# A change to a kernel

A Trainium2 kernel in raw Bass. Each change is traced through the code before it is run; then its result is given, and at the end why.

## The inputs

From the reference program:

~~~python
D_MODEL = 1024
BATCH = 1
SEQ = 1024
DEPTH = 1
DEC_BATCH = 1
DEC_SEQ = 64
PAST_LEN = 512
CHUNK = 64
Q_BLOCK = 128
D_LRU = 1024
N_LRU_HEADS = 8
LRU_HEAD = D_LRU // N_LRU_HEADS
CONV_W = 4
LRU_C = 8.0
N_HEADS = 8
N_KV_HEADS = 2
HEAD_DIM = 128
GROUP = N_HEADS // N_KV_HEADS
D_ATT = N_HEADS * HEAD_DIM
KV_DIM = N_KV_HEADS * HEAD_DIM
N_IDX_HEADS = 8
IDX_DIM = 64
TOPK_MAX = 256
D_MIX = D_LRU + D_ATT
IN_SPLITS = (D_LRU, D_LRU, D_ATT, KV_DIM, KV_DIM, D_ATT, N_IDX_HEADS * IDX_DIM, IDX_DIM, N_IDX_HEADS)
IN_OFFSETS = (1024, 2048, 3072, 3328, 3584, 4608, 5120, 5184)
D_IN = 5192
EPS = 1e-6
kernel_name = "hybrid_rglru_dsa_stream_step"
_drawn_inputs = setup_inputs
def setup_inputs(seed: int = 0) -> dict:
    key = jax.random.key(seed)
    ks = jax.random.split(key, 24)
    f32 = jnp.float32
    nrm = lambda k, s, sc: jax.random.normal(k, s, f32) * sc
    u = jax.random.uniform(ks[20], (DEPTH, D_LRU), f32, 0.9, 0.999)
    p = u ** (1.0 / LRU_C)
    lru_lambda = jnp.log(p) - jnp.log1p(-p)
    return {
        "x_prompt": nrm(ks[0], (BATCH, SEQ, D_MODEL), 1.0),
        "x_sample": nrm(ks[1], (DEC_BATCH, DEC_SEQ, D_MODEL), 1.0),
        "c_prompt": nrm(ks[2], (BATCH, D_MODEL), 1.0),
        "c_sample": nrm(ks[3], (DEC_BATCH, D_MODEL), 1.0),
        "cache_k": nrm(ks[4], (DEPTH, DEC_BATCH, PAST_LEN, N_KV_HEADS, HEAD_DIM), 1.0),
        "cache_v": nrm(ks[5], (DEPTH, DEC_BATCH, PAST_LEN, N_KV_HEADS, HEAD_DIM), 1.0),
        "cache_idx_k": nrm(ks[6], (DEPTH, DEC_BATCH, PAST_LEN, IDX_DIM), 1.0),
        "state_lru_h": nrm(ks[7], (DEPTH, DEC_BATCH, D_LRU), 0.5),
        "state_conv": nrm(ks[8], (DEPTH, DEC_BATCH, CONV_W - 1, D_LRU), 1.0),
        "w_mod": nrm(ks[9], (DEPTH, D_MODEL, 3 * D_MODEL), 0.5 * D_MODEL ** -0.5),
        "b_mod": nrm(ks[10], (DEPTH, 3 * D_MODEL), 0.02),
        "g_norm": 1.0 + nrm(ks[11], (DEPTH, D_MODEL), 0.02),
        "w_in": nrm(ks[12], (DEPTH, D_MODEL, D_IN), D_MODEL ** -0.5),
        "conv_w": nrm(ks[13], (DEPTH, CONV_W, D_LRU), CONV_W ** -0.5),
        "conv_b": nrm(ks[14], (DEPTH, D_LRU), 0.02),
        "w_r": nrm(ks[15], (DEPTH, N_LRU_HEADS, LRU_HEAD, LRU_HEAD), LRU_HEAD ** -0.5),
        "b_r": nrm(ks[16], (DEPTH, N_LRU_HEADS, LRU_HEAD), 0.02),
        "w_i": nrm(ks[17], (DEPTH, N_LRU_HEADS, LRU_HEAD, LRU_HEAD), LRU_HEAD ** -0.5),
        "b_i": nrm(ks[18], (DEPTH, N_LRU_HEADS, LRU_HEAD), 0.02),
        "lru_lambda": lru_lambda,
        "g_a": 1.0 + nrm(ks[19], (DEPTH, D_LRU), 0.02),
        "g_b": 1.0 + nrm(ks[21], (DEPTH, D_ATT), 0.02),
        "w_out": nrm(ks[22], (DEPTH, D_MIX, D_MODEL), D_MIX ** -0.5),
        "g_final": 1.0 + nrm(ks[23], (D_MODEL,), 0.02),
    }
def setup_inputs(seed=0):
    import zlib
    import numpy as np
    out = dict(_drawn_inputs(seed))
    spreads = {}
    factors = {'g_norm': 2.771, 'b_r': 8.0, 'b_i': 7.042, 'g_a': 8.0, 'g_b': 8.0, 'g_final': 2.902}
    for name, (base, spread) in spreads.items():
        noise = np.random.default_rng([zlib.crc32(name.encode()), seed]).standard_normal(out[name].shape)
        drawn = base * np.exp(spread * noise) if base else spread * noise
        out[name] = __import__('jax').numpy.asarray(drawn.astype(out[name].dtype))
    for name, factor in factors.items():
        out[name] = (out[name] * factor).astype(out[name].dtype)
    return out
~~~

## The kernel

This version passes the check below. Parts that the changes do not touch are left out, as marked.

~~~python
import concourse.bass as bass
import concourse.mybir as mybir
import numpy as np
from concourse.alu_op_type import AluOpType as ALU
F32 = mybir.dt.float32
F32R = mybir.dt.float32r
BF16 = mybir.dt.bfloat16
ACT = mybir.ActivationFunctionType
AX = mybir.AxisListType
P = 128
D = 1024
KT = D // P
T_PROMPT = 1024
T_SAMPLE = 64
S0 = T_PROMPT + 4
TP = S0 + T_SAMPLE
# ... lines 17 to 21 left out
NH, NKV, GROUP = 8, 2, 4
# ... lines 23 to 30 left out
NT = 9
# ... lines 32 to 38 left out
def tile_at(i):
    return (i * P, P) if i < NT - 1 else (S0, T_SAMPLE)
def keys_of(i):
    return (0, P * (i + 1)) if i < NT - 1 else (T_PROMPT, PAST + T_SAMPLE)
def pieces_of(i):
    n = keys_of(i)[1]
# ... lines 45 to 51 left out
def bias_at(i):
    return sum(P * (t + 1) for t in range(min(i, NT - 1)))
SCORES = score_at(NT - 1) + PAST + T_SAMPLE
# ... lines 55 to 77 stand in the diff
SHARED_ROUNDS = TOPK_S // 8
Q_ROUNDS = 13
TOPK_ROUNDS = TOPK_P // 8
def build(nc, a):
    def sem(name):
        return nc.alloc_semaphore(name)
    base = (nc.sbuf_base + 31) // 32 * 32
    def at(name, shape, dt, off):
        return nc.alloc_sbuf_tensor_at(name, shape, dt, offset=off)
# ... lines 87 to 91 left out
    class Zone:
        def __init__(self, start):
            self.start = self.end = start
        def take(self, name, shape, dt):
            t = at(name, shape, dt, self.end)
            self.end += nbytes(shape, dt)
            assert self.end <= nc.sbuf_usable_end, (name, self.end)
            return t
    keep = Zone(base)
    ident = keep.take("ident", [P, P], F32)
    ones = keep.take("ones", [P, P], F32)
# ... lines 103 to 110 left out
    ssq = keep.take("ssq", [P, 3, NT], F32)
# ... lines 112 to 121 left out
    hsq = keep.take("hsq", [P, TP], F32)
    zone_scores = keep.end
# ... lines 124 to 159 left out
    mult = z.take("mult", [P, TP], F32)
# ... lines 161 to 167 left out
    zx = Zone(zone_x)
    k_hi = zx.take("k_hi", [P, NKV, NKEY], F32R)
    k_lo = zx.take("k_lo", [P, NKV, NKEY], F32R)
    v_hi = zx.take("v_hi", [P, 13, NKV * P], F32R)
    v_lo = zx.take("v_lo", [P, 13, NKV * P], F32R)
    bias = zx.take("bias", [P, BIASES], BF16)
    zone_kv = zx.end
    z = Zone(zone_kv)
    k_raw = z.take("k_raw", [P, NKV, NKEY], F32)
    v_raw = at("v_raw", [P, 13, NKV * P], F32, zone_kv)
    z = Zone(max(z.end, zone_kv + nbytes([P, 13, 256], F32)))
    cache_k_rows = z.take("cache_k_rows", [P, 4, NKV * P], F32)
    z = Zone(zone_kv)
    pt_hi = z.take("pt_hi", [P, 2, 512], F32R)
# ... lines 182 to 192 stand in the diff
    woa_lo = z.take("woa_lo", [P, KT, D], F32R)
    q_raw = z.take("q_raw", [P, NH, P], F32)
    small = z.take("small", [P, 4, 8], F32)
    wo_raw = at("wo_raw", [P, 2, D], F32, zone_w)
    z = Zone(zone_x)
    wob_hi = z.take("wob_hi", [P, KT, D], F32R)
    wob_lo = z.take("wob_lo", [P, KT, D], F32R)
    x_res = z.take("x_res", [P, 2, D], F32)
    y_fin = z.take("y_fin", [P, 2, D], F32)
    z = Zone(zone_s)
    y_raw = z.take("y_raw", [P, 2, KT, P], F32)
    z = Zone(zone_wsplit)
    y_hi = z.take("y_hi", [P, 2, KT, P], F32R)
    y_lo = z.take("y_lo", [P, 2, KT, P], F32R)
    z = Zone(zone_scores)
    gate_rows = z.take("gate_rows", [P, 2, D], F32)
    gf_rows = z.take("gf_rows", [P, D], F32)
    acc = z.take("acc", [P, D], F32)
    ps = nc.alloc_psum_tensor("ps", [P, 8, 512], F32)
    q_s = nc.dram_tensor("q_scratch", [NH, P, TP], F32, kind="Internal").ap()
    k_s = nc.dram_tensor("k_scratch", [NKV, P, TP], F32, kind="Internal").ap()
    zb_s = nc.dram_tensor("zb_scratch", [NH, P, TP], F32, kind="Internal").ap()
    y_s = nc.dram_tensor("y_scratch", [2, KT, P, TP], F32, kind="Internal").ap()
# ... lines 216 to 218 left out
    def f32(ap):
        return ap.bitcast(F32)
# ... lines 221 to 290 left out
    ssa_ready = sem("ssa_ready")
# ... lines 292 to 298 left out
    k_hi_done = sem("k_hi_done")
    k_lo_done = sem("k_lo_done")
    v_in = sem("v_in")
# ... lines 302 to 317 stand in the diff
    mixed = sem("mixed")
    o_ready = sem("o_ready")
# ... lines 320 to 325 stand in the diff
    wo_hi_done = sem("wo_hi_done")
    wo_lo_done = sem("wo_lo_done")
# ... lines 328 to 342 left out
    def split3(k, w_part_hi, w_part_lo, x_hi, x_lo, out, first, last):
        nc.tensor.matmul(out, w_part_hi, x_hi, start=first, stop=False)
        nc.tensor.matmul(out, w_part_hi, x_lo, start=False, stop=False)
        return nc.tensor.matmul(out, w_part_lo, x_hi, start=False, stop=last)
    block = nc.Block()
    with block:
        @block.sync
        def _(sp):
# ... lines 351 to 389 left out
            sp.dma_start(a["ik_sample"].rearrange("l b t d -> (l b t) d"),
                         ikw_rows[0:T_SAMPLE, 8, 0:IDX]).then_inc(ik_out, 16)
            load_w(J_Q, QQ)
            load_w(J_Q + 1, QQ + P)
            def store_q(j, head, slot):
                sp.wait_ge(set_read, 3 * j + 3)
                sp.dma_start(q_s[bass.ds(head, 1)].rearrange("h p t -> (h p) t"), stage[:, slot, :]).then_inc(staged[slot], 16)
# ... lines 397 to 405 left out
            for m in range(4):
# ... lines 407 to 413 left out
                if m >= 1:
                    sp.wait_ge(kv_read, 3 * m)
                    sp.dma_start(kv_dst[m - 1][0], kv_rows[:, (m - 1) % 2, 0:8, :]).then_inc(kv_out[(m - 1) % 2], 16)
                    sp.dma_start(kv_dst[m - 1][1], kv_rows[0:T_SAMPLE, (m - 1) % 2, 8, :]).then_inc(kv_out[(m - 1) % 2], 16)
# ... lines 418 to 425 left out
            sp.dma_start(kv_dst[3][1], kv_rows[0:T_SAMPLE, 1, 8, :]).then_inc(kv_out[1], 16)
# ... lines 427 to 439 left out
            def store_zb(j, m, slot):
                sp.wait_ge(zb_scaled, m + 1)
                sp.dma_start(zb_s[bass.ds(m, 1)].rearrange("h p t -> (h p) t"), stage[:, slot, :]).then_inc(staged[slot], 16)
# ... lines 443 to 453 left out
            def load_values():
# ... lines 455 to 459 left out
                sp.dma_start(v_raw[0:T_SAMPLE, 12, :], a["v_sample"].rearrange(
# ... lines 461 to 468 left out
            for m in range(KT):
# ... lines 470 to 474 left out
                sp.dma_start(w_raw[:, slot, :, :], w_mod[:, :, 2 * D + P * m:2 * D + P * (m + 1)]).then_inc(w_landed[slot], 16)
# ... lines 476 to 481 left out
            def load_wo(k):
                if k < 2:
                    sp.wait_ge(gate_ready, KT)
                elif k < KT + 2:
                    sp.wait_ge(wo_lo_done, k - 1)
# ... lines 487 to 524 stand in the diff
            def load_y(e):
                t, half = e // 2, e % 2
                t0, rows_ = tile_at(t)
                if e >= 2:
                    sp.wait_ge(y_lo_done, e - 1)
                sp.dma_start(y_raw[:, e % 2, :, 0:rows_], y_s[half, :, :, t0:t0 + rows_].rearrange("k p t -> p k t")).then_inc(y_in[e % 2], 16)
            def load_x(t):
                rows_ = tile_at(t)[1]
# ... lines 533 to 535 left out
            def store_y(t):
                rows_ = tile_at(t)[1]
                sp.wait_ge(fin_done, t + 1)
# ... lines 539 to 545 stand in the diff
            load_x(0)
            load_x(1)
# ... lines 548 to 561 left out
        def _(pool):
            pool.memset(ident[:, :], 0.0).then_inc(const_zero, 1)
            pool.wait_ge(const_zero, 1)
            pool.affine_select(out=ident[:, :], in_=ident[:, :], compare_op=ALU.not_equal, fill=1.0, base=0,
                               pattern=[[-1, P]], channel_multiplier=1).then_inc(const_done, 1)
            pool.memset(ones[:, :], 1.0).then_inc(const_done, 1)
            pool.memset(x_t[:, :, T_PROMPT:S0], 0.0).then_inc(const_done, 1)
            pool.memset(hsq[:, :], 0.0).then_inc(hsq_step, 1)
# ... lines 570 to 581 left out
            def lru_step(i):
# ... lines 583 to 593 left out
                pool.tensor_tensor(hsq[:, :], hsq[:, :], mult[:, :], ALU.add).then_inc(hsq_step, 1)
            with pool.Fori(0, 8) as i:
                lru_step(i)
            def scale_zb(j, s, m, slot):
                pool.wait_ge(set_read, s * 3 + 3)
                pool.tensor_tensor(stage[:, slot, :], stage[:, slot, :],
                                   vec[:, bass.ds(m + V_GB, 1)].broadcast_to([P, TP]), ALU.mult).then_inc(zb_scaled, 1)
# ... lines 601 to 607 left out
            pool.tensor_tensor(k_lo[:, :, :], k_raw[:, :, :], f32(k_hi[:, :, :]), ALU.subtract).then_inc(k_lo_done, 1)
            pool.wait_ge(v_hi_done, 2)
# ... lines 610 to 639 stand in the diff
                pool.tensor_tensor(y_lo[:, e % 2, :, 0:rows_], y_raw[:, e % 2, :, 0:rows_],
                                   f32(y_hi[:, e % 2, :, 0:rows_]), ALU.subtract).then_inc(y_lo_done, 1)
        @block.scalar
        def _(act):
# ... lines 644 to 646 left out
            for i in range(NT):
                n = tile_at(i)[1]
# ... lines 649 to 651 left out
                nc.scalar.activation(stage[0:n, i % 2, 0:D], x_in[0:n, i, :], ACT.Square,
                                     accum_out=ssq[0:n, 0, i:i + 1]).then_inc(sq_done, 1)
# ... lines 654 to 661 left out
            for i in range(NT):
                t0, n = tile_at(i)
                act.wait_ge(xt_ready, i + 1)
                b = 2 * (i % 3)
                nc.scalar.activation(x_t[:, :, t0:t0 + n],
                                     ps[:, b:b + 2, :].rearrange("p b (k t) -> p (b k) t", t=P)[:, :, 0:n],
                                     ACT.Copy).then_inc(xt_read, 1)
            def split_w(slot, loads, s_before=None, width=P):
# ... lines 670 to 672 left out
                nc.scalar.activation(w_hi[:, slot, :, 0:width], w_raw[:, slot, :, 0:width], ACT.Copy).then_inc(w_hi_done, 1)
            split_w(0, 1, None, 72)
            split_w(1, 1)
            for k in range(KT):
                act.wait_ge(h_full, 2 * k + 2)
                nc.scalar.activation(h_hi[:, k, :], x_t[:, k, :], ACT.Copy).then_inc(h_hi_done, 1)
# ... lines 679 to 693 left out
            nc.scalar.activation(ikw_rows[:, 0:5, :], ps[:, 7, 0:360].rearrange("p (t w) -> p t w", w=72),
                                 ACT.Copy).then_inc(ik_read, 1)
            act.wait_ge(ik_t, 2)
            nc.scalar.activation(ikw_rows[:, 5:8, :], ps[:, 7, 0:216].rearrange("p (t w) -> p t w", w=72), ACT.Copy)
            nc.scalar.activation(ikw_rows[0:T_SAMPLE, 8, :], ps[0:T_SAMPLE, 7, 216:288], ACT.Copy).then_inc(ik_read, 1)
# ... lines 699 to 720 left out
            def read_rows(m):
# ... lines 722 to 728 left out
                nc.scalar.activation(kv_rows[:, slot, 0:4, :], ps[:, 6, :].rearrange("p (t w) -> p t w", w=P),
                                     ACT.Copy).then_inc(kv_read, 1)
                act.wait_ge(kv_t, 3 * m + 2)
                nc.scalar.activation(kv_rows[:, slot, 4:8, :], ps[:, 7, :].rearrange("p (t w) -> p t w", w=P),
                                     ACT.Copy).then_inc(kv_read, 1)
                act.wait_ge(kv_t, 3 * m + 3)
                nc.scalar.activation(kv_rows[0:T_SAMPLE, slot, 8, :], ps[0:T_SAMPLE, 6, 0:P], ACT.Copy).then_inc(kv_read, 1)
# ... lines 736 to 747 left out
            def lru_step(i):
# ... lines 749 to 752 left out
                nc.scalar.activation(cols[:, :].unsqueeze(2), vec[:, :].rearrange(
                    "p (v b) -> p v b", b=KT)[:, :, bass.ds(i, 1)], ACT.Copy).then_inc(cols_done, 1)
# ... lines 755 to 759 left out
                nc.scalar.activation(padded[:, S0:S0 + 3], cols[:, V_SC // 8:V_SC // 8 + 3],
                                     ACT.Copy).then_inc(pad_edge, 1)
# ... lines 762 to 766 left out
                nc.scalar.activation(gw_hi[:, :, :], gw_raw[:, :, :], ACT.Copy).then_inc(gw_hi_done, 1)
                act.wait_ge(taps, i * 3 + 4)
                nc.scalar.activation(conv_hi[:, :], conv[:, :], ACT.Copy).then_inc(conv_hi_done, 1)
# ... lines 770 to 779 left out
                nc.scalar.activation(mult[:, :], decay_t[:, :], ACT.Square).then_inc(decays, 1)
# ... lines 781 to 797 left out
            nc.scalar.activation(lasts_t[:, :], ps[0:64, 7, 0:P], ACT.Copy).then_inc(lasts_read, 1)
            act.wait_ge(k_in, 64)
            for g in range(NKV):
                act.wait_ge(ck_t, g + 1)
                nc.scalar.activation(k_raw[:, g, T_PROMPT:T_PROMPT + PAST], ps[:, 6 + g, :], ACT.Copy).then_inc(ck_read, 1)
            act.wait_ge(ck_read, 2)
            nc.scalar.activation(k_hi[:, :, :], k_raw[:, :, :], ACT.Copy).then_inc(k_hi_done, 1)
# ... lines 805 to 816 stand in the diff
            for kind, n in attention_order():
                if kind == "head":
                    i, g = PASSES[n // GROUP]
                    rows_, keys = tile_at(i)[1], keys_of(i)[1]
                    w = probs_of(n)[0:rows_, 0:keys]
# ... lines 822 to 834 stand in the diff
                    rows_, kr = tile_at(i)[1], key_tiles(i)[t][1]
                    act.wait_ge(turned, n + 1)
                    if n >= 2:
                        act.wait_ge(mixed, n - 1)
                    nc.scalar.activation(pt_hi[0:kr, n % 2, 0:GROUP * rows_], ps[0:kr, 4 + n % 2, 0:GROUP * rows_],
                                         ACT.Copy).then_inc(pt_hi_done, 1)
                elif kind == "out":
# ... lines 842 to 852 stand in the diff
            for b in range(2):
                act.wait_ge(grow_ready, b + 1)
                nc.scalar.activation(gate_rows[:, b, :].rearrange("p (c n) -> p c n", c=2), ps[:, 4 + 2 * b:6 + 2 * b, :],
                                     ACT.Copy).then_inc(grow_read, 1)
            def split_y(e):
                rows_ = tile_at(e // 2)[1]
# ... lines 859 to 861 left out
                nc.scalar.activation(y_hi[:, e % 2, :, 0:rows_], y_raw[:, e % 2, :, 0:rows_], ACT.Copy).then_inc(y_hi_done, 1)
            split_y(0)
            split_y(1)
            for t in range(NT):
                rows_ = tile_at(t)[1]
# ... lines 867 to 870 left out
                nc.scalar.activation(acc[0:rows_, :], y_fin[0:rows_, t % 2, :], ACT.Square,
                                     accum_out=ssq[0:rows_, 0, t:t + 1]).then_inc(fin_sq, 1)
# ... lines 873 to 875 left out
        def _(pe):
# ... lines 877 to 879 left out
            nc.tensor.transpose(ps[:, 7, 120:144], vrows[0:24, 1, :], ident[0:24, 0:24]).then_inc(vec_t, 1)
# ... lines 881 to 934 left out
            for i in range(NT):
                t0, n = tile_at(i)
# ... lines 937 to 948 left out
            for u, (i, h, p_) in enumerate(INDEX_UNITS):
                t0, rows_ = tile_at(i)
# ... lines 951 to 961 left out
            def turn_rows(m):
                slot = (J_K + m) % 2
                pe.wait_ge(set_read, 3 * (J_K + m) + 3)
                for part, tiles in enumerate((range(0, 4), range(4, 8), (8,))):
# ... lines 966 to 973 left out
                    for q, i in enumerate(tiles):
                        t0, n = tile_at(i)
# ... lines 976 to 1003 left out
            for i in range(NT):
                t0, n = tile_at(i)
                x = nc.tensor.matmul(ps[0:n, 6, 2 * i:2 * i + 2], hsq[:, t0:t0 + n], ones[:, 0:2], start=True, stop=True)
            x.then_inc(ssa_ready, 1)
            pe.wait_ge(lru, 56)
            nc.tensor.transpose(ps[0:64, 7, 0:P], lasts[:, :, :].rearrange("p v b -> p (v b)"), ident[:, :]).then_inc(lasts_ready, 1)
            pe.wait_ge(ck_in, 16)
            for g in range(NKV):
                pe.wait_ge(ssa_read if g == 0 else lasts_read, 1)
                for t in range(4):
                    x = nc.tensor.transpose(ps[:, 6 + g, P * t:P * (t + 1)], cache_k_rows[:, t, P * g:P * (g + 1)], ident[:, :])
                x.then_inc(ck_t, 1)
            pe.wait_ge(ck_read, 2)
            for m in range(KT):
# ... lines 1018 to 1020 left out
                    x = nc.tensor.matmul(ps[:, 7, 2 * m:2 * m + 2], w_raw[:, slot, k, :], silc[:, k, :],
                                         start=(k == 0), stop=(k == KT - 1))
# ... lines 1023 to 1038 stand in the diff
                if kind == "head":
                    p_ = n // GROUP
                    i, g = PASSES[p_]
# ... lines 1042 to 1049 stand in the diff
                        off, w = 512 * q, min(512, keys - 512 * q)
                        cols = slice(k0 + off, k0 + off + w)
                        x = split3(0, q_hi[:, h, 0:rows_], q_lo[:, h, 0:rows_], k_hi[:, g, cols], k_lo[:, g, cols],
                                   ps[0:rows_, 2 * (n % 2) + q, 0:w], True, True)
                    x.then_inc(qk_ready, 1)
                elif kind == "turn":
# ... lines 1056 to 1067 stand in the diff
                    i, g = PASSES[p_]
                    rows_ = tile_at(i)[1]
# ... lines 1070 to 1089 stand in the diff
                                         src[:, P * k:P * (k + 1)], start=True, stop=True)
                x.then_inc(grow_ready, 1)
            for e in range(2 * NT):
                t, half = e // 2, e % 2
                rows_ = tile_at(t)[1]
# ... lines 1095 to 1100 stand in the diff
                if e in (2, 3):
                    pe.wait_ge(grow_read, e - 1)
                if e >= 4:
                    pe.wait_ge(out_step, 4 * (t - 1))
                for k in range(KT):
                    for q in range(2):
                        cols = slice(512 * q, 512 * (q + 1))
# ... lines 1108 to 1111 left out
        def _(dve):
            V = nc.vector
            V.memset(ssq[:, :, :], 1.0).then_inc(init_done, 1)
# ... lines 1115 to 1117 left out
            def inv_rms(n, src, dst, rows_=P, cols=slice(0, NT)):
                v, q, t = norm_v[0:rows_, cols], norm_q[0:rows_, cols], norm_t[0:rows_, cols]
                src, dst = src[0:rows_, cols], dst[0:rows_, cols]
                V.tensor_scalar(v, src, 1.0 / D, EPS, ALU.mult, ALU.add).then_inc(rs_step, 1)
                dve.wait_ge(rs_sqrt, n + 1)
                V.reciprocal(dst, q).then_inc(rs_step, 1)
# ... lines 1124 to 1128 left out
                V.tensor_scalar(t, t, -0.5, 1.5, ALU.mult, ALU.add).then_inc(rs_step, 1)
# ... lines 1130 to 1138 left out
            steps = [0]
            def soft_next(ins):
                steps[0] += 1
                ins.then_inc(soft_step, 1)
                dve.wait_ge(soft_step, steps[0])
# ... lines 1144 to 1157 left out
            V.tensor_tensor(mod[:, :, :], ps[:, 6, 0:32].rearrange("p (m b) -> p m b", b=2),
                            vec[:, 0:16].unsqueeze(2).broadcast_to([P, 16, 2]), ALU.add).then_inc(mod_step, 1)
            dve.wait_ge(mod_step, 1)
            V.scalar_tensor_tensor(shiftscale[:, :, :], mod[:, 8:16, :], 1.0,
                                   vec[:, V_GN:V_GN + 8].unsqueeze(2).broadcast_to([P, 8, 2]),
                                   ALU.add, ALU.mult).then_inc(mod_step, 1)
# ... lines 1164 to 1169 left out
            for k in range(KT):
                for b, cols in ((0, slice(0, S0)), (1, slice(S0, TP))):
                    V.tensor_scalar(x_t[:, k, cols], x_t[:, k, cols], shiftscale[:, k, b:b + 1], mod[:, k, b:b + 1],
                                    ALU.mult, ALU.add).then_inc(h_full, 1)
# ... lines 1174 to 1190 left out
            V.tensor_scalar(iw[0:T_SAMPLE, 8, :], ikw_rows[0:T_SAMPLE, 8, IDX:72], IW_SCALE, None, ALU.mult).then_inc(iw_done, 1)
# ... lines 1192 to 1238 left out
            def lru_step(i):
# ... lines 1240 to 1244 left out
                for j in range(1, 4):
                    V.scalar_tensor_tensor(conv[:, :], padded[:, j:j + TP], col(V_CW + 8 * j), conv[:, :],
                                           ALU.mult, ALU.add).then_inc(taps, 1)
# ... lines 1248 to 1250 left out
                V.scalar_tensor_tensor(mult[:, :], mult[:, :], 1.0, tanh_t[:, :], ALU.add, ALU.mult).then_inc(mult_sq, 1)
# ... lines 1252 to 1261 left out
                V.tensor_tensor_scan(hidden[:, :], decay_t[:, :], mult[:, :], 0.0, ALU.mult, ALU.add).then_inc(lru, 1)
# ... lines 1263 to 1274 left out
            dve.wait_ge(ssa_ready, 1)
            V.tensor_copy(ssq[:, 1, 0:8], ps[:, 6, 0:16:2]).then_inc(out_small, 1)
            V.tensor_copy(ssq[0:T_SAMPLE, 1, 8:9], ps[0:T_SAMPLE, 6, 16:17]).then_inc(ssa_read, 1)
            dve.wait_ge(out_small, 1)
            dve.wait_ge(ssa_read, 1)
            inv_rms(1, ssq[:, 1, :], rstd[:, 1, :])
# ... lines 1281 to 1292 left out
            V.tensor_scalar(bias[0:T_SAMPLE, bias_at(8):], scores[0:T_SAMPLE, score_at(8):], TAKEN, BIAS,
                            ALU.not_equal, ALU.mult).then_inc(bias_done, 1)
            dve.wait_ge(bias_done, 5)
            dve.wait_ge(gate_ready, KT)
            V.tensor_tensor(gate_cols[:, :, :], ps[:, 7, 0:16].rearrange("p (m b) -> p m b", b=2),
# ... lines 1298 to 1312 stand in the diff
                    p_ = n // GROUP
                    i, g = PASSES[p_]
                    rows_, keys = tile_at(i)[1], keys_of(i)[1]
                    dve.wait_ge(qk_ready, n + 1)
                    if n >= 8:
                        dve.wait_ge(turned, TURNS_UPTO[p_ - 2])
# ... lines 1319 to 1321 left out
                    V.tensor_tensor_reduce(probs_of(n)[0:rows_, 0:keys], src, bias[0:rows_, bias_at(i):bias_at(i) + keys],
                                           1.0, NEG, ALU.add, ALU.max, small[0:rows_, 0, c:c + 1]).then_inc(logits, 1)
                    dve.wait_ge(logits, n + 1)
                    V.tensor_scalar(small[0:rows_, 1, c:c + 1], small[0:rows_, 0, c:c + 1], -SM_SCALE, None,
                                    ALU.mult).then_inc(max_neg, 1)
                    for u in waiting:
                        invert(u)
# ... lines 1329 to 1356 stand in the diff
            for b in range(2):
                dst = acc if b == 0 else y_fin[:, 0, :]
                for k in range(KT):
                    V.tensor_scalar(dst[:, P * k:P * (k + 1)], ident[:, :], gate_cols[:, k, b:b + 1], None,
                                    ALU.mult).then_inc(diag_done, 1)
            for k in range(KT):
                dve.wait_ge(wo_hi_done, KT + k + 1)
                V.tensor_tensor(wob_lo[:, k, :], wo_raw[:, k % 2, :], f32(wob_hi[:, k, :]), ALU.subtract).then_inc(wob_lo_done, 1)
            dve.wait_ge(gf_in, 16)
            dve.wait_ge(grow_read, 2)
            for t in range(NT):
                rows_ = tile_at(t)[1]
                r = slice(0, rows_)
# ... lines 1370 to 1378 left out
                V.scalar_tensor_tensor(acc[r, :], banks(2 * t + 1), rstd[r, 2, t:t + 1], acc[r, :],
                                       ALU.mult, ALU.add).then_inc(out_step, 1)
# ... lines 1381 to 1386 left out
                V.tensor_tensor(y, acc[r, :], x_res[r, t % 2, :], ALU.add).then_inc(out_step, 1)
# ... lines 1388 to 1390 left out
TURNS_UPTO = [sum(len(key_tiles(i)) for i, _ in PASSES[:p + 1]) for p in range(len(PASSES))]
# ... lines 1392 to 1413 left out
~~~

## The check

Each version is built for the chip and then run in the instruction-level simulator with its race detector on. The run must end, and the outputs must be finite and agree with the reference within bounds. A version can fail by a data race, a semaphore race, a deadlock, NaN or inf, wrong values, a read of memory that it has not written, or a refusal by the build. The simulator fills memory that was never written with NaN and refuses most reads of bytes that still belong to an earlier tile.

## Change 1, to the kernel above

~~~diff
--- before.py
+++ after.py
@@ -55,23 +55,29 @@
 BIASES = bias_at(NT - 1) + PAST + T_SAMPLE
 INDEX_TILES = (7, 6, 5, 4, 3, 2, 8)
 INDEX_UNITS = [(i, h, p) for i in INDEX_TILES for h in range(NH) for p in range(len(pieces_of(i)))]
-PASSES = [(i, g) for i in (7, 6, 5, 4, 3, 2, 1, 0, 8) for g in range(NKV)]
+PASSES = [(i, g) for i in (0, 1, 8, 2, 3, 4, 5, 6, 7) for g in range(NKV)]
 def key_tiles(i):
     k0, n = keys_of(i)
     return [(k0 + P * t, min(P, n - P * t)) for t in range((n + P - 1) // P)]
 def attention_order():
-    steps = [("head", u) for u in range(GROUP)]
+    steps = [("head", u) for u in range(GROUP)] + [("turn", 0)]
     x = 0
     for a, (i, g) in enumerate(PASSES):
         kts = len(key_tiles(i))
-        heads = list(range(GROUP * (a + 1), GROUP * (a + 2))) if a + 1 < len(PASSES) else []
+        more = a + 1 < len(PASSES)
+        heads = [("head", u) for u in range(GROUP * (a + 1), GROUP * (a + 2))] if more else []
+        at_once = -(-GROUP // max(1, kts - 3))
         for t in range(kts):
-            steps.append(("turn", x + t))
-            due = len(heads) if t == kts - 1 else max(0, GROUP * (t + 1) // kts - (GROUP - len(heads)))
-            for _ in range(min(due, len(heads))):
-                steps.append(("head", heads.pop(0)))
-            steps.append(("mix", x + t))
-        x += kts
+            last = t == kts - 1
+            if last:
+                steps += heads
+                heads = []
+            if more or not last:
+                steps.append(("turn", x + 1))
+            steps.append(("mix", x))
+            x += 1
+            steps += heads[:at_once]
+            heads = heads[at_once:]
         steps.append(("out", a))
     return steps
 TURNS = [(a, t) for a, (i, g) in enumerate(PASSES) for t in range(len(key_tiles(i)))]
@@ -182,11 +188,14 @@
     pt_lo = z.take("pt_lo", [P, 2, 512], F32R)
     q_hi = z.take("q_hi", [P, NH, P], F32R)
     q_lo = z.take("q_lo", [P, NH, P], F32R)
+    diag_b = z.take("diag_b", [P, 4, P], F32)
     z = Zone(zone_s)
     silu_zb = z.take("silu_zb", [P, NH, P], F32)
     y_b = z.take("y_b", [P, 512], F32)
     o_sq = z.take("o_sq", [P, 512], F32)
-    probs_a = at("probs_a", [P, 4, D], F32, zone_scores)
+    z = Zone(zone_scores)
+    probs_a = z.take("probs_a", [P, 4, D], F32)
+    diag_a = z.take("diag_a", [P, 4, P], F32)
     probs_b = at("probs_b", [P, 4, D], F32, zone_wsplit)
     z = Zone(zone_h)
     woa_hi = z.take("woa_hi", [P, KT, D], F32R)
@@ -302,16 +311,16 @@
     v_hi_done = sem("v_hi_done")
     v_lo_done = sem("v_lo_done")
     bias_done = sem("bias_done")
-    q_in = sem("q_in")
+    q_in = [sem(f"q_in{i}") for i in range(2)]
     q_hi_done = sem("q_hi_done")
     q_lo_done = sem("q_lo_done")
-    zb_in = sem("zb_in")
+    zb_in = [sem(f"zb_in{i}") for i in range(2)]
     qk_ready = sem("qk_ready")
     logits = sem("logits")
     max_neg = sem("max_neg")
     exp_done = sem("exp_done")
     inv_done = sem("inv_done")
-    probs_done = sem("probs_done")
+    diag_ready = sem("diag_ready")
     turned = sem("turned")
     pt_hi_done = sem("pt_hi_done")
     pt_lo_done = sem("pt_lo_done")
@@ -320,6 +329,7 @@
     o_sq_done = sem("o_sq_done")
     yb_done = sem("yb_done")
     yb_out = sem("yb_out")
+    osum = sem("osum")
     ssb_ready = sem("ssb_ready")
     ssb_read = sem("ssb_read")
     wo_in = [sem(f"wo_in{i}") for i in range(2)]
@@ -487,38 +497,43 @@
                 else:
                     sp.wait_ge(wob_lo_done, k - KT - 1)
                 sp.dma_start(wo_raw[:, k % 2, :], w_out[k]).then_inc(wo_in[k % 2], 16)
-            def load_q(n):
-                i = PASSES[2 * n][0]
+            def load_q(p_):
+                i, g = PASSES[p_]
                 t0, rows_ = tile_at(i)
-                if n == 0:
+                if p_ == 0:
                     sp.wait_ge(v_lo_done, 2)
                     for s in range(2):
                         sp.wait_ge(staged[s], 16 * 9)
-                else:
-                    sp.wait_ge(q_lo_done, n)
-                sp.dma_start(q_raw[:, :, 0:rows_], q_s[:, :, t0:t0 + rows_].rearrange("h p t -> p h t")).then_inc(q_in, 16)
-            def load_zb(n):
-                i = PASSES[2 * n][0]
+                if p_ >= 2:
+                    sp.wait_ge(q_lo_done, p_ - 1)
+                heads = slice(GROUP * g, GROUP * (g + 1))
+                sp.dma_start(q_raw[:, heads, 0:rows_],
+                             q_s[heads, :, t0:t0 + rows_].rearrange("h p t -> p h t")).then_inc(q_in[g], 16)
+            def load_zb(p_):
+                i, g = PASSES[p_]
                 t0, rows_ = tile_at(i)
-                if n >= 1:
-                    sp.wait_ge(yb_done, 2 * n)
-                sp.dma_start(silu_zb[:, :, 0:rows_], zb_s[:, :, t0:t0 + rows_].rearrange("h p t -> p h t")).then_inc(zb_in, 16)
+                if p_ >= 2:
+                    sp.wait_ge(yb_done, p_ - 1)
+                heads = slice(GROUP * g, GROUP * (g + 1))
+                sp.dma_start(silu_zb[:, heads, 0:rows_],
+                             zb_s[heads, :, t0:t0 + rows_].rearrange("h p t -> p h t")).then_inc(zb_in[g], 16)
+            load_q(0)
+            load_q(1)
+            load_zb(0)
+            load_zb(1)
             load_wo(0)
             load_wo(1)
-            load_q(0)
-            load_zb(0)
             for p_, (i, g) in enumerate(PASSES):
-                n = p_ // 2
                 t0, rows_ = tile_at(i)
-                if g == 0 and n + 1 < NT:
-                    load_q(n + 1)
-                if 2 <= p_ + 2 < KT:
+                if p_ + 2 < len(PASSES):
+                    load_q(p_ + 2)
+                if p_ + 2 < KT:
                     load_wo(p_ + 2)
                 sp.wait_ge(yb_done, p_ + 1)
                 sp.dma_start(y_s[1, GROUP * g:GROUP * (g + 1), :, t0:t0 + rows_].rearrange("h p t -> p h t"),
                              y_b[:, 0:GROUP * rows_].rearrange("p (h t) -> p h t", h=GROUP)).then_inc(yb_out, 16)
-                if g == 1 and n + 1 < NT:
-                    load_zb(n + 1)
+                if p_ + 2 < len(PASSES):
+                    load_zb(p_ + 2)
             for k in range(KT, 2 * KT):
                 load_wo(k)
             sp.dma_start(gf_rows[:, :], a["g_final"].rearrange("(b d) -> b d", b=1).broadcast_to([P, D])).then_inc(gf_in, 16)
@@ -539,7 +554,7 @@
                 sp.dma_start(row_slice(y_rows, t), y_fin[0:rows_, t % 2, :]).then_inc(y_out[t % 2], 16)
             sp.wait_ge(ya_out, 128)
             sp.wait_ge(yb_out, 16 * len(PASSES))
-            sp.wait_ge(ssb_ready, len(PASSES))
+            sp.wait_ge(osum, 3 * len(PASSES) + 1)
             sp.wait_ge(mixed, len(TURNS))
             for e in range(2):
                 load_y(e)
@@ -610,30 +625,33 @@
             pool.tensor_tensor(v_lo[:, 0:12, :], v_raw[:, 0:12, :], f32(v_hi[:, 0:12, :]), ALU.subtract).then_inc(v_lo_done, 1)
             pool.tensor_tensor(v_lo[0:T_SAMPLE, 12, :], v_raw[0:T_SAMPLE, 12, :],
                                f32(v_hi[0:T_SAMPLE, 12, :]), ALU.subtract).then_inc(v_lo_done, 1)
-            def probs_of(u):
-                return probs_a[:, u % 8, :] if u % 8 < 4 else probs_b[:, u % 8 - 4, :]
-            def split_q(n):
-                rows_ = tile_at(PASSES[2 * n][0])[1]
-                pool.wait_ge(q_hi_done, n + 1)
-                pool.tensor_tensor(q_lo[:, :, 0:rows_], q_raw[:, :, 0:rows_], f32(q_hi[:, :, 0:rows_]),
+            def split_q(p_):
+                i, g = PASSES[p_]
+                rows_ = tile_at(i)[1]
+                heads = slice(GROUP * g, GROUP * (g + 1))
+                pool.wait_ge(q_hi_done, p_ + 1)
+                pool.tensor_tensor(q_lo[:, heads, 0:rows_], q_raw[:, heads, 0:rows_], f32(q_hi[:, heads, 0:rows_]),
                                    ALU.subtract).then_inc(q_lo_done, 1)
             split_q(0)
-            for u in range(GROUP * len(PASSES)):
-                p_ = u // GROUP
-                i, g = PASSES[p_]
-                n = keys_of(i)[1]
-                rows_ = tile_at(i)[1]
-                pool.wait_ge(inv_done, u + 1)
-                w = probs_of(u)[0:rows_, 0:n]
-                pool.tensor_tensor(w, w, small[0:rows_, 3, u % 8:u % 8 + 1].broadcast_to([rows_, n]),
-                                   ALU.mult).then_inc(probs_done, 1)
-                if u % GROUP == GROUP - 1:
-                    if g == 1 and p_ // 2 + 1 < NT:
-                        split_q(p_ // 2 + 1)
-                    if p_ < KT:
+            pool.wait_ge(ssa_ready, 1)
+            pool.memset(hsq[:, :], 0.0).then_inc(osum, 1)
+            for kind, n in attention_order():
+                if kind == "head":
+                    p_ = n // GROUP
+                    if n % GROUP == 0 and p_ + 1 < len(PASSES):
+                        split_q(p_ + 1)
+                    if n % GROUP == GROUP - 1 and p_ < KT:
                         pool.wait_ge(wo_hi_done, p_ + 1)
                         pool.tensor_tensor(woa_lo[:, p_, :], wo_raw[:, p_ % 2, :], f32(woa_hi[:, p_, :]),
                                            ALU.subtract).then_inc(wo_lo_done, 1)
+                elif kind == "out":
+                    t0, r = tile_at(PASSES[n][0])
+                    pool.wait_ge(o_sq_done, n + 1)
+                    pool.tensor_tensor(o_sq[:, 0:2 * r], o_sq[:, 0:2 * r], o_sq[:, 2 * r:4 * r], ALU.add).then_inc(osum, 1)
+                    pool.wait_ge(osum, 3 * n + 2)
+                    pool.tensor_tensor(o_sq[:, 0:r], o_sq[:, 0:r], o_sq[:, r:2 * r], ALU.add).then_inc(osum, 1)
+                    pool.wait_ge(osum, 3 * n + 3)
+                    pool.tensor_tensor(hsq[:, t0:t0 + r], hsq[:, t0:t0 + r], o_sq[:, 0:r], ALU.add).then_inc(osum, 1)
             for e in range(2 * NT):
                 rows_ = tile_at(e // 2)[1]
                 pool.wait_ge(y_hi_done, e + 1)
@@ -805,12 +823,14 @@
             act.wait_ge(v_in, 48)
             nc.scalar.activation(v_hi[:, 0:12, :], v_raw[:, 0:12, :], ACT.Copy).then_inc(v_hi_done, 1)
             nc.scalar.activation(v_hi[0:T_SAMPLE, 12, :], v_raw[0:T_SAMPLE, 12, :], ACT.Copy).then_inc(v_hi_done, 1)
-            def split_q(n):
-                rows_ = tile_at(PASSES[2 * n][0])[1]
-                act.wait_ge(q_in, 16 * (n + 1))
-                if n >= 1:
-                    act.wait_ge(qk_ready, 8 * n)
-                nc.scalar.activation(q_hi[:, :, 0:rows_], q_raw[:, :, 0:rows_], ACT.Copy).then_inc(q_hi_done, 1)
+            def split_q(p_):
+                i, g = PASSES[p_]
+                rows_ = tile_at(i)[1]
+                heads = slice(GROUP * g, GROUP * (g + 1))
+                act.wait_ge(q_in[g], 16 * (p_ // 2 + 1))
+                if p_ >= 2:
+                    act.wait_ge(qk_ready, GROUP * (p_ - 1))
+                nc.scalar.activation(q_hi[:, heads, 0:rows_], q_raw[:, heads, 0:rows_], ACT.Copy).then_inc(q_hi_done, 1)
             def probs_of(u):
                 return probs_a[:, u % 8, :] if u % 8 < 4 else probs_b[:, u % 8 - 4, :]
             split_q(0)
@@ -822,13 +842,12 @@
                     act.wait_ge(max_neg, n + 1)
                     nc.scalar.activation(w, w, ACT.Exp, bias=small[0:rows_, 1, n % 8:n % 8 + 1], scale=SM_SCALE,
                                          accum_out=small[0:rows_, 2, n % 8:n % 8 + 1]).then_inc(exp_done, 1)
-                    if n % GROUP == GROUP - 1:
-                        p_ = n // GROUP
-                        if g == 1 and p_ // 2 + 1 < NT:
-                            split_q(p_ // 2 + 1)
-                        if p_ < KT:
-                            act.wait_ge(wo_in[p_ % 2], 16 * (p_ // 2 + 1))
-                            nc.scalar.activation(woa_hi[:, p_, :], wo_raw[:, p_ % 2, :], ACT.Copy).then_inc(wo_hi_done, 1)
+                    p_ = n // GROUP
+                    if n % GROUP == 0 and p_ + 1 < len(PASSES):
+                        split_q(p_ + 1)
+                    if n % GROUP == GROUP - 1 and p_ < KT:
+                        act.wait_ge(wo_in[p_ % 2], 16 * (p_ // 2 + 1))
+                        nc.scalar.activation(woa_hi[:, p_, :], wo_raw[:, p_ % 2, :], ACT.Copy).then_inc(wo_hi_done, 1)
                 elif kind == "turn":
                     p_, t = TURNS[n]
                     i = PASSES[p_][0]
@@ -842,11 +861,11 @@
                     rows_ = tile_at(PASSES[n][0])[1]
                     act.wait_ge(mixed, TURNS_UPTO[n])
                     if n >= 1:
-                        act.wait_ge(ssb_ready, n)
-                    nc.scalar.activation(o_sq[:, 0:GROUP * rows_], ps[:, 6, 0:GROUP * rows_], ACT.Square).then_inc(o_sq_done, 1)
+                        act.wait_ge(osum, 3 * n + 1)
+                    nc.scalar.activation(o_sq[:, 0:GROUP * rows_], ps[:, 6 + n % 2, 0:GROUP * rows_], ACT.Square).then_inc(o_sq_done, 1)
             root(2)
             act.wait_ge(pt_lo_done, len(TURNS))
-            act.wait_ge(q_lo_done, NT)
+            act.wait_ge(q_lo_done, len(PASSES))
             for k in range(KT, 2 * KT):
                 act.wait_ge(wo_in[k % 2], 16 * (k // 2 + 1))
                 nc.scalar.activation(wob_hi[:, k - KT, :], wo_raw[:, k % 2, :], ACT.Copy).then_inc(wo_hi_done, 1)
@@ -1023,16 +1042,8 @@
                 x.then_inc(gate_ready, 1)
             def probs_of(u):
                 return probs_a[:, u % 8, :] if u % 8 < 4 else probs_b[:, u % 8 - 4, :]
-            def square_sums(p_):
-                i, g = PASSES[p_]
-                rows_ = tile_at(i)[1]
-                pe.wait_ge(o_sq_done, p_ + 1)
-                if g == 0 and p_ >= 2:
-                    pe.wait_ge(ssb_read, p_ // 2)
-                for h in range(GROUP):
-                    x = nc.tensor.matmul(ps[0:rows_, 7, 0:2], o_sq[:, rows_ * h:rows_ * (h + 1)], ones[:, 0:2],
-                                         start=(g == 0 and h == 0), stop=(g == 1 and h == GROUP - 1))
-                x.then_inc(ssb_ready, 1)
+            def diag_of(u):
+                return diag_a[:, u % 8, :] if u % 8 < 4 else diag_b[:, u % 8 - 4, :]
             pe.wait_ge(gate_read, 1)
             pe.wait_ge(k_lo_done, 1)
             for kind, n in attention_order():
@@ -1042,8 +1053,8 @@
                     rows_ = tile_at(i)[1]
                     k0, keys = keys_of(i)
                     h = n % 8
-                    if h == 0:
-                        pe.wait_ge(q_lo_done, p_ // 2 + 1)
+                    if n % GROUP == 0:
+                        pe.wait_ge(q_lo_done, p_ + 1)
                     if n >= 2:
                         pe.wait_ge(logits, n - 1)
                     for q in range((keys + 511) // 512):
@@ -1056,12 +1067,14 @@
                     p_, t = TURNS[n]
                     i = PASSES[p_][0]
                     rows_, kr = tile_at(i)[1], key_tiles(i)[t][1]
-                    pe.wait_ge(probs_done, GROUP * (p_ + 1))
+                    pe.wait_ge(diag_ready, GROUP * (p_ + 1))
                     if n >= 2:
                         pe.wait_ge(pt_lo_done, n - 1)
                     for h in range(GROUP):
-                        x = nc.tensor.transpose(ps[0:kr, 4 + n % 2, rows_ * h:rows_ * (h + 1)],
-                                                probs_of(GROUP * p_ + h)[0:rows_, P * t:P * t + kr], ident[0:rows_, 0:rows_])
+                        u = GROUP * p_ + h
+                        x = nc.tensor.matmul(ps[0:kr, 4 + n % 2, rows_ * h:rows_ * (h + 1)],
+                                             probs_of(u)[0:rows_, P * t:P * t + kr], diag_of(u)[0:rows_, 0:rows_],
+                                             start=True, stop=True)
                     x.then_inc(turned, 1)
                 elif kind == "mix":
                     p_, t = TURNS[n]
@@ -1070,20 +1083,23 @@
                     key, kr = key_tiles(i)[t]
                     if n == 0:
                         pe.wait_ge(v_lo_done, 2)
-                    if t == 0 and p_ >= 1:
-                        square_sums(p_ - 1)
-                        pe.wait_ge(yb_done, p_)
+                    if t == 0 and p_ >= 2:
+                        pe.wait_ge(o_sq_done, p_ - 1)
+                        pe.wait_ge(yb_done, p_ - 1)
                     pe.wait_ge(pt_lo_done, n + 1)
                     kt, cols = key // P, slice(P * g, P * (g + 1))
                     split3(0, v_hi[0:kr, kt, cols], v_lo[0:kr, kt, cols], pt_hi[0:kr, n % 2, 0:GROUP * rows_],
-                           pt_lo[0:kr, n % 2, 0:GROUP * rows_], ps[:, 6, 0:GROUP * rows_],
+                           pt_lo[0:kr, n % 2, 0:GROUP * rows_], ps[:, 6 + p_ % 2, 0:GROUP * rows_],
                            t == 0, t == len(key_tiles(i)) - 1).then_inc(mixed, 1)
-            square_sums(len(PASSES) - 1)
+            pe.wait_ge(osum, 3 * len(PASSES) + 1)
+            for i in range(NT):
+                t0, n = tile_at(i)
+                x = nc.tensor.matmul(ps[0:n, 0, 2 * i:2 * i + 2], hsq[:, t0:t0 + n], ones[:, 0:2], start=True, stop=True)
+            x.then_inc(ssb_ready, 1)
             for b in range(2):
                 pe.wait_ge(diag_done, 8 * (b + 1))
                 src = acc if b == 0 else y_fin[:, 0, :]
                 if b == 1:
-                    pe.wait_ge(ssb_read, NT)
                     pe.wait_ge(yb_done, len(PASSES))
                 for k in range(KT):
                     x = nc.tensor.matmul(ps[:, 4 + 2 * b + k // 4, P * (k % 4):P * (k % 4 + 1)], ones[:, :],
@@ -1095,6 +1111,7 @@
                 wh, wl = (woa_hi, woa_lo) if half == 0 else (wob_hi, wob_lo)
                 pe.wait_ge(y_lo_done, e + 1)
                 if e == 0:
+                    pe.wait_ge(ssb_read, 2)
                     pe.wait_ge(wo_lo_done, KT)
                 if e == 1:
                     pe.wait_ge(wob_lo_done, KT)
@@ -1298,15 +1315,15 @@
                             vec[:, V_GATE:V_GATE + 8].unsqueeze(2).broadcast_to([P, 8, 2]), ALU.add).then_inc(gate_read, 1)
             def probs_of(u):
                 return probs_a[:, u % 8, :] if u % 8 < 4 else probs_b[:, u % 8 - 4, :]
+            def diag_of(u):
+                return diag_a[:, u % 8, :] if u % 8 < 4 else diag_b[:, u % 8 - 4, :]
             def invert(u):
-                rows_ = tile_at(PASSES[u // GROUP][0])[1]
+                r = tile_at(PASSES[u // GROUP][0])[1]
                 dve.wait_ge(exp_done, u + 1)
-                V.reciprocal(small[0:rows_, 3, u % 8:u % 8 + 1], small[0:rows_, 2, u % 8:u % 8 + 1]).then_inc(inv_done, 1)
-            def read_ssb(n):
-                i = PASSES[2 * n][0]
-                rows_ = tile_at(i)[1]
-                dve.wait_ge(ssb_ready, 2 * n + 2)
-                V.tensor_copy(ssq[0:rows_, 2, i:i + 1], ps[0:rows_, 7, 0:1]).then_inc(ssb_read, 1)
+                V.reciprocal(small[0:r, 3, u % 8:u % 8 + 1], small[0:r, 2, u % 8:u % 8 + 1]).then_inc(inv_done, 1)
+                dve.wait_ge(inv_done, u + 1)
+                V.tensor_scalar(diag_of(u)[0:r, 0:r], ident[0:r, 0:r], small[0:r, 3, u % 8:u % 8 + 1], None,
+                                ALU.mult).then_inc(diag_ready, 1)
             waiting = []
             for kind, n in attention_order():
                 if kind == "head":
@@ -1329,28 +1346,28 @@
                     waiting = [n]
                 elif kind == "turn":
                     p_, t = TURNS[n]
+                    i = PASSES[p_][0]
+                    rows_, kr = tile_at(i)[1], key_tiles(i)[t][1]
                     for u in waiting:
                         invert(u)
                     waiting = []
-                    i = PASSES[p_][0]
-                    rows_, kr = tile_at(i)[1], key_tiles(i)[t][1]
                     dve.wait_ge(pt_hi_done, n + 1)
                     V.tensor_tensor(pt_lo[0:kr, n % 2, 0:GROUP * rows_], ps[0:kr, 4 + n % 2, 0:GROUP * rows_],
                                     f32(pt_hi[0:kr, n % 2, 0:GROUP * rows_]), ALU.subtract).then_inc(pt_lo_done, 1)
                 elif kind == "out":
                     i, g = PASSES[n]
                     rows_ = tile_at(i)[1]
-                    dve.wait_ge(o_sq_done, n + 1)
-                    dve.wait_ge(zb_in, 16 * (n // 2 + 1))
+                    dve.wait_ge(mixed, TURNS_UPTO[n])
+                    dve.wait_ge(zb_in[g], 16 * (n // 2 + 1))
                     if n >= 1:
                         dve.wait_ge(yb_out, 16 * n)
                     V.tensor_tensor(y_b[:, 0:GROUP * rows_].rearrange("p (h t) -> p h t", h=GROUP),
-                                    ps[:, 6, 0:GROUP * rows_].rearrange("p (h t) -> p h t", h=GROUP),
+                                    ps[:, 6 + n % 2, 0:GROUP * rows_].rearrange("p (h t) -> p h t", h=GROUP),
                                     silu_zb[:, GROUP * g:GROUP * (g + 1), 0:rows_], ALU.mult).then_inc(yb_done, 1)
-                    if g == 0 and n >= 2:
-                        read_ssb(n // 2 - 1)
-            read_ssb(NT - 1)
-            dve.wait_ge(ssb_read, NT)
+            dve.wait_ge(ssb_ready, 1)
+            V.tensor_copy(ssq[:, 2, 0:8], ps[:, 0, 0:16:2]).then_inc(ssb_read, 1)
+            V.tensor_copy(ssq[0:T_SAMPLE, 2, 8:9], ps[0:T_SAMPLE, 0, 16:17]).then_inc(ssb_read, 1)
+            dve.wait_ge(ssb_read, 2)
             inv_rms(2, ssq[:, 2, :], rstd[:, 2, :])
             dve.wait_ge(turned, len(TURNS))
             dve.wait_ge(mixed, len(TURNS))
~~~

### Trace

1. Hunks in order.
- PASSES order is now 0, 1, 8, 2..7. `attention_order` puts turn x+1 ahead of mix x.
- New SBUF: `diag_b` after `q_lo`, `diag_a` after `probs_a`.
- Semaphores: `q_in` and `zb_in` become pairs; `probs_done` becomes `diag_ready`; `osum` is new.
- sync: q and zb loads go per pass, and `load_wo(0/1)` comes later.
- gpsimd: the probs scaling goes; `hsq` is cleared and o_sq sums are folded into it.
- scalar: per-pass `split_q`; Square reads bank 6+n%2.
- tensor: turns become matmuls with a diagonal; mixes alternate banks 6/7; one square-sum block goes to bank 0.
- vector: `invert` builds the diagonal; out waits `mixed`; one ssb read.

2. Order, first trips. Tile 0 has kts=1, so at_once=4. Steps: heads 0-3, turn 0; pass 0: heads 4-7, turn 1, mix 0, out 0; pass 1: heads 8-11, turn 2, mix 1, out 1; pass 2 (kts=2): turn 3, mix 2, heads 12-15, turn 4, mix 3, out 2. Turn 4 is pass 3's first, and heads 12-15 precede it. With kts=8, at_once=1 and four heads follow t=0..3. The last pass omits its final look-ahead turn and the look-ahead heads. Every turn and mix occurs once.

3. Could the look-ahead deadlock or overwrite pt slots? PE turn n waits `pt_lo_done, n - 1`; ACT waits `mixed, n - 1`, which is mix n-2. PE issues mix n-2 before turn n. PE, ACT, DVE and Pool walk one list, and a turn's last `invert` comes from `for u in waiting: invert(u)` ahead of DVE's wait on `pt_hi_done`. No cycle appears.

4. Space and aliasing, from zone_x: k_hi+k_lo 25600, v_hi+v_lo 26624, bias 10368 (5184 × 2), so zone_kv = 62592. pt, q_hi and q_lo take 16384, and diag_b is 78976..81024. y_fin already ends at 81920, so nothing passes the old limit there. diag_b overlaps the last 1024 bytes of cache_k_rows (up to zone_kv+17408). PE read those before `ck_t`, and the diagonal follows `exp_done`, far down that chain. y_fin slot 1 overwrites diag_b only after DVE's `dve.wait_ge(turned, len(TURNS))`. diag_a is zone_scores+16384..18432, just past acc. DVE writes it after reading the scores (`bias_done, 5`). The full zone layout is left out.

5. Diagonal reuse: slot u%8 repeats after 8 heads. DVE head n>=8 waits `turned, TURNS_UPTO[p_ - 2]` before its later `invert`, so pass p-2 has been read. `dve.wait_ge(inv_done, u + 1)` covers the same-engine read of the reciprocal, which the Trainium skill's VectorE page says the pipeline drain does not make safe. PE's `diag_ready, GROUP * (p_ + 1)` also implies the exps. The fp32 matmul has lhsT [rows, kr] and rhs [rows, rows], giving [kr, rows] in a bank; four heads at 128 fill 512 columns. Zero times a finite probability stays zero, so the values equal the scaled transpose.

6. q pipeline. Prologue: load 0 and 1. ACT split p waits `q_in[g], 16*(p//2+1)` and `qk_ready, 4(p-1)`. For p=2 that is 4: heads 0-3 have released half g=0. Pool split p+1 sits at head 4p. load_q(p) waits `q_lo_done, p - 1`, so pass p-2's raw rows are consumed and its semaphore has one transfer in flight. Last: 1+17=18 splits, matching `act.wait_ge(q_lo_done, len(PASSES))`. In iteration p sync needs `wo_lo_done` p+1, produced at Pool head 4p+3, which precedes out p-1. No cycle. The zb halves wait `yb_done, p_ - 1` likewise.

7. Moving load_q ahead of `load_wo`'s gate_ready wait: are q_raw bytes free? `v_lo_done` 2 and both `staged` 144 remain. Other tenants in omitted lines are not guessed at.

8. osum: memset 1, then three per pass. ACT Square n waits 3n+1, so o_sq has been folded. Pool waits 3n+2 and 3n+3 between adds; the next pass's 3n+5 covers the hsq update of the same columns. Final total 55 = 3*18+1 for PE and sync. The memset follows `ssa_ready`, after hsq's earlier reader. The columns cover all nine tiles, with tile 8 at 1028..1092.

9. Square sums in bank 0: the last logits reads precede `diag_ready` 72 on DVE. Rows 0..127 of columns 0..15 and rows 0..63 of 16..17 are written, and then the even columns among them are read, nothing more. PE e=0 waits `ssb_read, 2`. Nine starts in one bank clear bits, not data.

10. Banks 6/7: mix for p>=2 waits `o_sq_done, p - 1` and `yb_done, p - 1`, covering passes up to p-2. Pass 1's first use of bank 7 follows `gate_read`. Is the removed DVE `o_sq_done` wait dangerous? ACT Square and DVE multiply now both read bank 6+n%2 after the same `mixed` count, with nothing ordering them. No byte is written, so no value is at stake. The Trainium skill's PSUM page says ScalarE and VectorE reading the same bank × quadrant together raise a collision on silicon and may return wrong data. That remains a real exposure; the lines do not settle whether a detector working on conflicting accesses reports two reads.

11. Tail: ACT's last out waits for every mix before `wob_hi` overwrites k and v. DVE waits turned and mixed before overwriting. Sync waits osum 55 before y_raw covers o_sq, and `yb_out` covers y_b. Grow rows wait `yb_done` 18 before banks 6/7, and osum has already covered the Square.

12. Weighing: slots, counts, shapes and sums all close. The riskiest access is the unordered pair of bank reads in step 10. Write against read is closed by `pe.wait_ge(o_sq_done, p_ - 1)` with `yb_done`, and read against read alters no data. The forecast is a pass, with a PSUM conflict report as the main alternative.

Verdict before the run: it passes the check (chance of passing: 68 in 100).

### Result

The version failed with a data race.

~~~text
PsumBankConflict: PSUM bank conflict (core 0): DVE READ(ps) and the earlier Activation READ(ps) both use PSUM bank 6, partitions 0-31, and nothing orders them: the earlier instruction is Activation instruction #448 and engine DVE is only synchronized with Activation instructions through #447.
Prior Instruction I-1761 : ACT Activation wait:S[mixed]>=1 out=[dt.float32@o_sq_118_set:[[512, 128], [1, 512]]] in=[dt.float32@ps_set+3072:[[4096, 128], [1, 512]], 0, 1, 0] func=ActivationFunctionType.Square  update:S[o_sq_done]++1
Current Instruction I-7260 : DVE TensorTensor wait:S[zb_in0]>=16 out=[dt.float32@y_b_117_set:[[512, 128], [1, 512]]] in=[dt.float32@ps_set+3072:[[4096, 128], [1, 512]], dt.float32@silu_zb_116_set:[[1024, 128], [1, 512]]] op=AluOpType.mult  update:S[yb_done]++1
~~~

## Trying a fix

Step 10 found this. Activation instruction #448, the Square of pass 0, and DVE's multiply both read bank 6 after `mixed` 1; DVE is synchronized only through #447. The repair tried here orders DVE's read behind the Square, which `o_sq_done` n + 1 does for both banks.

~~~diff
--- before.py
+++ after.py
@@ -1358,5 +1358,5 @@
                     i, g = PASSES[n]
                     rows_ = tile_at(i)[1]
-                    dve.wait_ge(mixed, TURNS_UPTO[n])
+                    dve.wait_ge(o_sq_done, n + 1)
                     dve.wait_ge(zb_in[g], 16 * (n // 2 + 1))
                     if n >= 1:
~~~

ACT raises `o_sq_done` only after its Square, and that Square waits `mixed`, so DVE's read follows both the last mix and ACT's read. No cycle follows: Square n needs Pool's fold of pass n-1, which needs only the earlier Square. Bank reuse already waits for both readers. What remains is a later fault that the early stop hid, in the `osum` chain, the reordered loads or the left-out layout; the counts close, so a pass is likelier. Chance of passing: 83 in 100.

The patched version passed the check.

The pass confirms that making DVE's multiply wait for the Square removes the conflict; the patched version was not run on a chip. It cures the fault, and gives up the overlap of two reads of one bank. A wait for `yb_done` n + 1 before ACT's Square would order the two reads the other way round; it was not run. The forecast's "needs only the earlier Square" is false: in Pool's program order the fold also follows waits on `q_hi_done` and, for early passes, `wo_hi_done`.

## Why change 1 failed

The rule that decides the case is that two engines may not use one PSUM bank × quadrant at once, and that two reads count. The message applies it, and the Trainium skill's PSUM page states it for a ScalarE read with a VectorE read. Before the change, `dve.wait_ge(o_sq_done, n + 1)` ordered these lines.

A chip would be exposed as well: that page measured the pairing with overlapping streams, with error 1004 on 20 of 20 executes and colliding reads mostly returning wrong data. Whether these two reads overlap on silicon was not run.

The trace in hindsight. Step 10 reached the exact pair and said "nothing ordering them", then let it go with "No byte is written, so no value is at stake". It assumed that a race needs a write, although its own next sentence, from the page it cited, says that such reads may return wrong data: a value was at stake. Its doubt whether the detector reports two reads is settled by the run. Step 12 repeated that "read against read alters no data" and forecast a pass on it. Step 10's claim that PE's waits on `o_sq_done` and `yb_done` protect the next mix holds. The patched version passed, so the check shows no second fault.

To carry over. When a change removes or retargets a wait in a kernel where two engines use one PSUM bank and quadrant, check that the remaining waits still order the two instructions, reads and writes alike. Two unordered reads there, one by ScalarE and one by VectorE, are a fault on their own.
